# A change to a kernel

A Trainium2 kernel in raw Bass for eight cores. Each change is traced through the code before it is run; then its result is given, and at the end why.

## The inputs

From the reference program:

~~~python
D_MODEL = 2048
BATCH = 2
SEQ = 8192
DEPTH = 1
DEC_BATCH = 128
DEC_SEQ = 4
PAST_LEN = 16384
PAGE_SIZE = 128
HEAD_DIM = 64
N_HEADS = D_MODEL // (2 * HEAD_DIM)
N_KV_HEADS = 4
GROUP = N_HEADS // N_KV_HEADS
ATT_W = N_HEADS * HEAD_DIM
KV_W = N_KV_HEADS * HEAD_DIM
WINDOW = 128
BLOCK = WINDOW
D_CONV = D_MODEL // 2
CONV_W = 31
N_BRANCH = 2
D_FF = 4 * D_MODEL
IN_W = ATT_W + 2 * KV_W + 2 * D_CONV + N_BRANCH * D_MODEL
EPS = 1e-6
NEG = -1e30
ATTN_SCALE = HEAD_DIM ** -0.5
kernel_name = "hybrid_swa_sink_conformer_gated_decode_step"
def setup_inputs(seed: int = 0) -> dict:
    key = jax.random.key(seed)
    ks = jax.random.split(key, 24)
    f32 = jnp.float32
    def nrm(k, shape, scale):
        return jax.random.normal(k, shape, f32) * scale
    return {
        "x_prompt": nrm(ks[0], (BATCH, SEQ, D_MODEL), 1.0),
        "x_sample": nrm(ks[1], (DEC_BATCH, DEC_SEQ, D_MODEL), 1.0),
        "cache_k": nrm(ks[2], (DEPTH, DEC_BATCH, WINDOW, N_KV_HEADS, HEAD_DIM), 1.0),
        "cache_v": nrm(ks[3], (DEPTH, DEC_BATCH, WINDOW, N_KV_HEADS, HEAD_DIM), 1.0),
        "state_conv": nrm(ks[4], (DEPTH, DEC_BATCH, CONV_W - 1, D_CONV), 0.5),
        "norm1_g": 1.0 + nrm(ks[5], (DEPTH, D_MODEL), 0.02),
        "w_in": nrm(ks[6], (DEPTH, D_MODEL, IN_W), D_MODEL ** -0.5),
        "b_gate": nrm(ks[7], (DEPTH, N_BRANCH * D_MODEL), 0.01),
        "sink": nrm(ks[8], (DEPTH, N_HEADS), 0.5),
        "w_attn_o": nrm(ks[9], (DEPTH, ATT_W, D_MODEL), ATT_W ** -0.5),
        "conv_w": nrm(ks[10], (DEPTH, CONV_W, D_CONV), CONV_W ** -0.5),
        "conv_b": nrm(ks[11], (DEPTH, D_CONV), 0.01),
        "cln_g": 1.0 + nrm(ks[12], (DEPTH, D_CONV), 0.02),
        "cln_b": nrm(ks[13], (DEPTH, D_CONV), 0.01),
        "w_conv_o": nrm(ks[14], (DEPTH, D_CONV, D_MODEL), D_CONV ** -0.5),
        "w_out": nrm(ks[15], (DEPTH, D_MODEL, D_MODEL), D_MODEL ** -0.5),
        "norm2_g": 1.0 + nrm(ks[16], (DEPTH, D_MODEL), 0.02),
        "w_up": nrm(ks[17], (DEPTH, D_MODEL, D_FF), D_MODEL ** -0.5),
        "w_down": nrm(ks[18], (DEPTH, D_FF, D_MODEL), D_FF ** -0.5),
        "norm_f_g": 1.0 + nrm(ks[19], (D_MODEL,), 0.02),
    }
~~~

## The kernel

This version passes the check below. Parts that the changes do not touch are left out, as marked.

~~~python
import numpy as np
from contextlib import ExitStack
import concourse.bass as bass
import concourse.mybir as mybir
from concourse.bass_utils import run_bass_kernel_spmd
F32 = mybir.dt.float32
BF16 = mybir.dt.bfloat16
AF = mybir.ActivationFunctionType
ALU = mybir.AluOpType
AX = mybir.AxisListType
D = 2048
IN_W = 7680
DFF = 8192
EPS = 1e-6
NEG = 1e30
SCALE = 0.125
NCORES = 8
NTOK = 2112
GROUPS = [dict(nb=5, b0=0, halo=128, samp=0), dict(nb=6, b0=5, halo=0, samp=0), dict(nb=5, b0=11, halo=0, samp=64)]
TMAX = 768
V_G1, V_G2, V_GF, V_BG, V_CB, V_LG, V_LB, V_SK, V_SS, V_N = 0, 16, 32, 48, 80, 88, 96, 104, 120, 121
class Prog:
    ENG = ["pe", "act", "dve", "pool", "sp"]
    def __init__(self, nc, es):
        self.nc, self.es = nc, es
        self.streams = {e: [] for e in self.ENG}
        self.semh = {}
        self.cnt = {}
        self.seen = {e: {} for e in self.ENG}
        self.res = {}
        self.regions = {}
        for e in self.ENG:
            self._sem("e_" + e)
    def _sem(self, name):
        if name not in self.semh:
            self.semh[name] = self.es.enter_context(self.nc.semaphore(name))
            self.cnt[name] = 0
        return self.semh[name]
    def _r(self, k):
        if k not in self.res:
            self.res[k] = [{}, {}]
        return self.res[k]
    @staticmethod
    def _merge(d, s):
        for k, v in s.items():
            if d.get(k, 0) < v:
                d[k] = v
    def _deps(self, eng, reads, writes):
        deps = {}
        for k in reads:
# ... lines 51 to 57 left out
        for s, v in deps.items():
# ... lines 59 to 62 left out
            self.seen[eng][s] = v
            waits.append((s, v))
        return waits
    def _commit(self, me, reads, writes):
        for k in reads:
            self._merge(self._r(k)[1], me)
        for k in writes:
            r = self._r(k)
            r[0] = dict(me)
            r[1] = {}
    def do(self, eng, name, reads=(), writes=(), inc=True, **kw):
        waits = self._deps(eng, reads, writes)
        my = "e_" + eng
        val = self.cnt[my] + 1
        if inc:
            self.cnt[my] = val
        self._commit({my: val}, reads, writes)
        self.streams[eng].append((waits, (name, (), kw), (my, 1) if inc else None))
    def dmas(self, q, pairs, reads=(), writes=(), sem="d_misc"):
        self._sem(sem)
        waits = self._deps(q, reads, writes)
        prev = self.cnt[sem]
        if prev > 0 and self.seen[q].get(sem, 0) < prev:
            self.seen[q][sem] = prev
            waits.append((sem, prev))
        for out, in_ in pairs:
            self.cnt[sem] += 16
            self.streams[q].append((waits, ("dma_start", (), dict(out=out, in_=in_)), (sem, 16)))
            waits = []
        self._commit({sem: self.cnt[sem]}, reads, writes)
    def place(self, region, entries):
        old = self.regions.get(region, [])
        for k, lo, hi in entries:
            deps = {}
            for k2, lo2, hi2 in old:
                if lo2 < hi and lo < hi2:
                    r = self._r(k2)
                    self._merge(deps, r[0])
                    self._merge(deps, r[1])
            self._merge(self._r(k)[1], deps)
        kept = [o for o in old if not any(lo <= o[1] and o[2] <= hi for _, lo, hi in entries)]
        self.regions[region] = list(entries) + kept
    def emit(self):
        nc = self.nc
        fin = [(s, v) for s, v in self.cnt.items() if v > 0]
        self.streams["sp"].append((fin, None, None))
        with nc.Block() as block:
            def run(engobj, name):
                for waits, fn, inc in self.streams[name]:
                    for s, v in waits:
                        engobj.wait_ge(self.semh[s], v)
                    if fn is None:
                        continue
                    ins = getattr(engobj, fn[0])(*fn[1], **fn[2])
                    if inc is not None:
                        ins.then_inc(self.semh[inc[0]], inc[1])
            @block.tensor
            def _(e):
                run(e, "pe")
            @block.scalar
            def _(e):
                run(e, "act")
            @block.vector
            def _(e):
                run(e, "dve")
            @block.gpsimd
            def _(e):
                run(e, "pool")
            @block.sync
            def _(e):
                run(e, "sp")
def build():
    nc = bass.Bass("TRN2", target_bir_lowering=False)
    es = ExitStack()
    with es:
        def din(name, shape, dt=F32):
            return nc.dram_tensor(name, list(shape), dt, kind="ExternalInput").ap()
        def dout(name, shape, dt=F32):
            return nc.dram_tensor(name, list(shape), dt, kind="ExternalOutput").ap()
# ... lines 142 to 152 left out
        wdx = din("wdx", [8, 128, 32, 32])
# ... lines 154 to 167 left out
        uscr = nc.dram_tensor("uscr", [3, 8, 128, 800], BF16, kind="Internal").ap()
        sscr = nc.dram_tensor("sscr", [8, 128, 560], BF16, kind="Internal").ap()
        def sb(name, shape, dt):
            return es.enter_context(nc.sbuf_tensor(name, list(shape), dt))
        N_ = sb("N", [128, 16 * TMAX], BF16)
        R2 = sb("R2", [128, 16 * TMAX], F32)
        MIX = sb("MIX", [128, 12800], BF16)
        GT = sb("GT", [128, 6400], F32)
        wsl = [sb(f"w{i}", [128, 16, 512], BF16) for i in range(3)]
        TMP = sb("TMP", [128, 2304], F32)
        AT = sb("AT", [128, 4128], BF16)
        PTn = [sb(f"PTn{i}", [128, 128], BF16) for i in range(2)]
        ring = [sb(f"ring{i}", [128, 384], F32) for i in range(2)]
        wd = [sb(f"wd{i}", [128, 32, 32], BF16) for i in range(2)]
# ... lines 182 to 186 left out
        onesC = sb("onesC", [128, 128], F32)
# ... lines 188 to 194 left out
        ps = [es.enter_context(nc.psum_tensor(f"ps{i}", [128, 512], F32)) for i in range(8)]
        P = Prog(nc, es)
        do, dmas, place = P.do, P.dmas, P.place
        nf = N_[:, :]
        r2f = R2[:, :]
        r2b = R2[:, :].bitcast(BF16)
        mxb = MIX[:, :]
# ... lines 202 to 204 left out
        tf = TMP[:, :]
        Pb = [AT[:, i * 520:(i + 1) * 520].rearrange("p (g c) -> p g c", g=4) for i in range(4)]
        PT = [AT[:, 2080 + i * 1024:2080 + (i + 1) * 1024] for i in range(2)]
        atf = AT[:, :].bitcast(F32)
        seq = {}
        def nxt(name, n):
            seq[name] = (seq.get(name, -1) + 1) % n
            return seq[name]
        rings = {"d": list(range(8)), "S": [4, 5], "T": [6], "O": [7], "C": [4, 5, 6, 7]}
        def bank(r):
            return rings[r][nxt("bank" + r, len(rings[r]))]
        def dense_banks(n):
            rings["d"] = list(range(n))
        slabs = []
        slab_at = [0, 0]
        def load_slab():
            i = slab_at[0]
            slab_at[0] += 1
            prefetch(i + 3)
            return i % 3
        def prefetch(n):
            while slab_at[1] < min(n, len(slabs)):
                j = slab_at[1]
                slab_at[1] += 1
                dmas("pool", [(wsl[j % 3][:, :, :], slabs[j])], reads=slab_dep.pop(j, []), writes=[f"w{j % 3}"], sem=f"d_w{j % 3}")
        slab_dep = {}
        def cols(w, c0, r0=0):
            return w[r0:r0 + 2048, c0:c0 + 512].rearrange("(k p) c -> p k c", p=128)
        def dense(s, m, n, rhs, rk, nk=16, k0=0):
            b = bank("d")
            for kc in range(nk):
                do("pe", "matmul", [f"w{s}"] + rk(kc), [f"ps{b}"], inc=(kc == nk - 1), out=ps[b][:, 0:n],
                   lhsT=wsl[s][:, k0 + kc, m * 128:(m + 1) * 128], rhs=rhs(kc), start=(kc == 0), stop=(kc == nk - 1))
            return b
        def run(main, side=None, per=1.0):
            credit = 0.0
            for _ in main:
                credit += per
                while side is not None and credit >= 1.0:
                    credit -= 1.0
                    if next(side, "end") == "end":
                        side = None
            return side
        def drain(g):
            if g is not None:
                for _ in g:
                    pass
# ... lines 252 to 256 left out
        def consts():
            dmas("pool", [(msk[:, :, :], masks[:, :, :]), (smk[:, :], smask[:, :]), (idb[:, :], ident[:, :])],
                 writes=["msk"], sem="d_msk")
            do("dve", "tensor_scalar", ["vec"], ["cst"], out=hvec[:, :], in0=vec[:, V_LG:V_LG + 16], scalar1=0.5,
               scalar2=None, op0=ALU.mult)
            do("dve", "tensor_scalar", ["vec"], ["cst"], out=hbg[:, :], in0=vec[:, V_BG:V_BG + 32], scalar1=0.5,
               scalar2=None, op0=ALU.mult)
            do("dve", "tensor_scalar", ["vec"], ["cst"], out=nsk[:, :], in0=vec[:, V_SK:V_SK + 17], scalar1=-1.0,
               scalar2=None, op0=ALU.mult)
        class Grp:
            pass
        def mk(g):
            G = Grp()
# ... lines 270 to 291 left out
            def view(name, nk, c):
                nonlocal o
                v = r2b[:, o:o + nk * c].rearrange("p (k c) -> p k c", c=c)
                G.lay[name] = (2 * o, 2 * c)
                o += nk * c
                return v
# ... lines 298 to 311 left out
        def nk_(G, c0, n):
            return [f"nT{i}" for i, (t0, w, _) in enumerate(G.tiles) if t0 < c0 + n and c0 < t0 + w]
        def phase1(G):
# ... lines 315 to 323 left out
            def xv(i):
                xi, w = i % 3, G.tiles[i][1]
                return f"x{xi}", mxf[:, xi * 2048:xi * 2048 + 16 * w].rearrange("p (k t) -> p k t", k=16)
            def load(i):
                k, x = xv(i)
                src = G.tiles[i][2]
                dmas("sp", [(x, xf[src] if src is not None else xsf[:, :, :])], writes=[k], sem="d_" + k)
# ... lines 331 to 343 left out
            def back(i):
                k, x = xv(i)
                t0, w, _ = G.tiles[i]
                S = ring[i % 2][:, 0:w]
# ... lines 348 to 374 left out
        def ucols(G):
            lo = G.HL - 32 if G.HL else 0
            W = G.T - lo
            return lo, W, [(lo, W // 2), (lo + W // 2, W // 2)], gtf[:, 0:4 * W].rearrange("p (m c) -> p m c", c=W)
        def ua_stage(G, hf):
            lo, W, cs, uat = ucols(G)
            if hf == 0:
                place("GATES", [(f"ua{m}", m * W * 4, (m + 1) * W * 4) for m in range(4)])
            s = load_slab()
            for m in range(4):
                for c0, n in cs:
                    b = dense(s, m, n, lambda kc: G.nT[:, kc, c0:c0 + n], lambda kc: nk_(G, c0, n))
                    do("act", "activation", [f"ps{b}"], [f"ua{m}"], out=uat[:, m, c0 - lo:c0 - lo + n], in_=ps[b][:, 0:n],
                       func=AF.Copy, scale=0.5)
                    yield
        def ub_stage(G, hf):
            lo, W, cs, uat = ucols(G)
            ut = gtf[:, 3200:3200 + 768].rearrange("p (k c) -> p k c", c=96)
            s = load_slab()
            if hf == 0:
                uo, us = G.lay["u"]
                place("R2", [(f"uT{c}", uo + c * us, uo + (c + 1) * us) for c in range(8)])
                if not G.HL:
                    do("act", "copy", ["cuT"], [f"uT{c}" for c in range(8)], out=G.uT[:, :, 0:32], in_=cuT[:, :, :])
                if G.SA:
                    bo, bs = G.lay["b"]
                    place("R2", [(f"ub{c}", bo + c * bs, bo + (c + 1) * bs) for c in range(8)] + [("ubs", bo, bo + 8 * bs)])
                    dmas("pool", [(G.ub[:, :, 0:31, :], stf[:, :, :, :])], writes=["ubs"], sem="d_ubs")
            for m in range(4):
                ch = hf * 4 + m
                for c0, n in cs:
                    b = dense(s, m, n, lambda kc: G.nT[:, kc, c0:c0 + n], lambda kc: nk_(G, c0, n))
                    ri = nxt("ring", 2)
                    do("act", "activation", [f"ps{b}"], [f"ring{ri}"], out=ring[ri][:, 0:n], in_=ps[b][:, 0:n],
                       func=AF.Tanh, scale=0.5)
                    def glu(out, a, e, wk):
                        do("dve", "scalar_tensor_tensor", [f"ring{ri}", f"ua{m}"], [wk], out=out, in0=ring[ri][:, a - c0:e - c0],
                           scalar=1.0, in1=uat[:, m, a - lo:e - lo], op0=ALU.add, op1=ALU.mult)
                    e = min(c0 + n, G.HL + G.TP)
                    glu(G.uT[:, ch, c0 - G.HL + 32:e - G.HL + 32], c0, e, f"uT{ch}")
                    if G.SA and c0 + n == G.T:
                        t0 = G.HL + G.TP
                        glu(G.ub[:, ch, 31:35, :].rearrange("p r b -> p (r b)"), t0, G.T, f"ub{ch}")
                        glu(ut[:, ch, :], G.T - 96, G.T, "tail")
                    yield
            hs = slice(hf * 4, hf * 4 + 4)
            dmas("sp", [(uscr[G.g, hs, :, 0:G.UW].rearrange("k p c -> p k c"), G.uT[:, hs, :])],
                 reads=[f"uT{c}" for c in range(hf * 4, hf * 4 + 4)], writes=[f"us{hf}"], sem=f"d_us{hf}")
            if G.SA:
                dmas("sp", [(sscr[hs].rearrange("k p c -> p k c"), G.ub[:, hs, :, :].rearrange("p k r b -> p k (r b)"))],
                     reads=["ubs"] + [f"ub{c}" for c in range(hf * 4, hf * 4 + 4)], writes=[f"ss{hf}"], sem=f"d_ss{hf}")
            if hf == 1:
                if G.SA:
                    dmas("sp", [(u_o[:, :, :], ut)], reads=["tail"], sem="d_o2")
                if not G.last:
                    do("act", "copy", [f"uT{c}" for c in range(8)], ["cuT"], out=cuT[:, :, :], in_=G.uT[:, :, G.TP:G.TP + 32])
        def kv_stage(G):
# ... lines 432 to 439 left out
            if G.SA:
                place("GATES", [("tail", 12800, 19456)])
                place("MIX", [("KcT", 0, 8192), ("vcb", 8192, 16384), ("vs8", 16384, 20480), ("qc", 20480, 21504)])
                dmas("pool", [(mxb[:, 0:4096].rearrange("p (a b w) -> p a b w", a=2, b=16), kcf[:, :, :, :])], writes=["KcT"],
                     sem="d_kc")
                dmas("pool", [(mxb[:, 4096:8192].rearrange("p (b c) -> p b c", c=256), cv.rearrange("b w c -> w b c"))],
                     writes=["vcb"], sem="d_vc")
            lo = 0 if G.HL else 128
            if not G.HL:
                do("act", "copy", ["ckT"], ["kT"], out=G.kT[:, :, 0:128], in_=ckT[:, :, :])
                do("act", "copy", ["cvt"], ["v0"], out=G.vt[:, 0, :], in_=cvt[:, :])
            cs = [(0, G.T // 2), (G.T // 2, G.T // 2)]
            for m in range(2):
                for c0, n in cs:
                    b = dense(s, m, n, lambda kc: G.nT[:, kc, c0:c0 + n], lambda kc: nk_(G, c0, n))
                    do("act", "activation", [f"ps{b}"], ["kT"], out=G.kT[:, m, lo + c0:lo + c0 + n], in_=ps[b][:, 0:n], func=AF.Copy)
                    if G.SA and c0 + n == G.T:
                        do("act", "activation", [f"ps{b}"], ["tail"], out=kst[:, m, :], in_=ps[b][:, n - 192:n], func=AF.Copy)
                    yield
            for t0, w, src in G.tiles:
                b = bank("d")
                vi = t0 // 128 + (0 if G.HL else 1)
                for kc in range(16):
                    do("pe", "matmul", [f"w{s}"] + nk_(G, t0, w), [f"ps{b}"], inc=(kc == 15), out=ps[b][0:w, 0:256],
                       lhsT=G.nT[:, kc, t0:t0 + w], rhs=wsl[s][:, kc, 256:512], start=(kc == 0), stop=(kc == 15))
                do("dve", "tensor_copy", [f"ps{b}"], [f"v{vi}"], out=G.vt[0:w, vi, :], in_=ps[b][0:w, 0:256])
                if G.SA and vi >= G.nb:
                    do("dve", "tensor_copy", [f"ps{b}"], ["tail"], out=(vst if w == 128 else vst2)[0:w, :], in_=ps[b][0:w, 0:256])
                yield
            if G.SA:
                dmas("sp", [(k_o[:, :, :], kst), (v_o[:, :], vst), (vs_o[:, :], vst2[0:64, :])], reads=["tail"], sem="d_o3")
            if not G.last:
                do("act", "copy", ["kT"], ["ckT"], out=ckT[:, :, :], in_=G.kT[:, :, G.TP:G.TP + 128])
                do("act", "copy", [f"v{G.nb}"], ["cvt"], out=cvt[:, :], in_=G.vt[:, G.nb, :])
        def q_stage(G, hf):
            qo, qs = G.lay["q"]
            nbk = G.nb + (1 if G.SA else 0)
            place("R2", [(f"q{hf}_{i}", qo + hf * 4 * qs, qo + (hf + 1) * 4 * qs) for i in range(nbk)])
            s = load_slab()
            for m in range(4):
                for c0, n in G.ch:
                    b = dense(s, m, n, lambda kc: G.nT[:, kc, G.HL + c0:G.HL + c0 + n], lambda kc: nk_(G, G.HL + c0, n))
                    do("dve", "tensor_scalar", [f"ps{b}"], [f"q{hf}_{i}" for i in range(c0 // 128, (c0 + n + 127) // 128)],
                       out=G.qT[:, hf * 4 + m, c0:c0 + n], in0=ps[b][:, 0:n], scalar1=-SCALE, scalar2=None, op0=ALU.mult)
                    yield
        def conv_stage(G):
            def load_wd(ch):
                dmas("pool", [(wd[ch % 2][:, :, :], wdx[ch])], writes=[f"wd{ch % 2}"], sem=f"d_wd{ch % 2}")
            load_wd(0)
            load_wd(1)
            yield
            L = G.TP + 28
            size = (4 * L + (2048 if G.SA else 0)) * 2
            nb = min(4, 25600 // size)
            place("MIX", [(f"X{i}", i * size, (i + 1) * size) for i in range(nb)])
            X, XS = [], []
            for i in range(nb):
                o = i * size // 2
                X.append(mxb[:, o:o + 4 * L].rearrange("p (g c) -> p g c", c=L))
                XS.append(mxb[:, o + 4 * L:o + 4 * L + 2048].rearrange("p (g r b) -> p g r b", g=4, b=16) if G.SA else None)
            def load_x(ch):
                i = ch % nb
                W = 800
                pairs = []
                for tap in range(4):
                    src = uscr[G.g, ch].rearrange("(g c) w -> c g w", c=32)[:, :, 1 + tap:1 + tap + L]
                    pairs.append((X[i][32 * tap:32 * tap + 32, :, :], src))
                    if G.SA:
                        src = sscr[ch].rearrange("(g c) w -> c g w", c=32)[:, :, 16 * tap:16 * tap + 512]
                        pairs.append((XS[i][32 * tap:32 * tap + 32, :, :, :].rearrange("p g r b -> p g (r b)"), src))
                dmas("sp", pairs, reads=[f"us{ch // 4}"] + ([f"ss{ch // 4}"] if G.SA else []), writes=[f"X{i}"], sem=f"d_X{i}")
            for ch in range(nb):
                load_x(ch)
            xl = nb
            yield
            place("TMP", [("S1", 0, 3072), ("S2", 3072, 6144), ("cq0", 6144, 7680), ("cq1", 7680, 9216)])
            S1, S2, cq = tf[:, 0:G.NM], tf[:, 768:768 + G.NM], tf[:, 1536:1536 + G.NM]
            so, ss = G.lay["s"]
            place("R2", [(f"s{c}", so + c * ss, so + (c + 1) * ss) for c in range(8)])
            for ch in range(8):
                i, wi = ch % nb, ch % 2
                segs = [(c0, n, X[i], c0) for c0, n in G.pch] + ([(G.TP, 64, None, 0)] if G.SA else [])
                bs = []
                for c0, n, xx, o in segs:
                    b = bank("C")
                    bs.append(b)
                    for s in range(8):
                        for g in range(4):
                            rhs = xx[:, g, o + 4 * s:o + 4 * s + n] if xx is not None else XS[i][:, g, 4 * s:4 * s + 4, :]
                            do("pe", "matmul", [f"X{i}", f"wd{wi}"], [f"ps{b}"], inc=(s == 7 and g == 3),
                               out=ps[b][32 * g:32 * g + 32, 0:n], lhsT=wd[wi][:, g * 8 + s, :], rhs=rhs,
                               start=(s == 0), stop=(s == 7))
                if xl < 8:
                    load_x(xl)
                    xl += 1
                if ch + 2 < 8:
                    load_wd(ch + 2)
                lo, hi = ch * 4 * G.NM, (ch + 1) * 4 * G.NM
                place("R2", [(f"c{ch}", lo, hi)])
                for (c0, n, xx, o), b in zip(segs, bs):
                    do("act", "activation", [f"ps{b}", "vec"], [f"c{ch}"], out=G.c[:, ch, c0:c0 + n], in_=ps[b][:, 0:n],
                       func=AF.Identity, bias=vec[:, V_CB + ch:V_CB + ch + 1])
                yield
                if ch == 0:
                    do("act", "activation", ["c0"], ["S2"], out=S2, in_=G.c[:, 0, :], func=AF.Square)
                else:
                    do("act", "activation", [f"c{ch}"], ["cq0", "cq1"], out=cq, in_=G.c[:, ch, :], func=AF.Square)
                    do("pool", "tensor_tensor", [f"c{ch}"] + (["S1"] if ch > 1 else ["c0"]), ["S1"], out=S1,
                       in0=(S1 if ch > 1 else G.c[:, 0, :]), in1=G.c[:, ch, :], op=ALU.add)
                    do("pool", "tensor_tensor", ["cq0", "cq1", "S2"], ["S2"], out=S2, in0=S2, in1=cq, op=ALU.add)
                yield
            bM, bQ = [], []
            for c0, n in G.ch:
                for src, key, lst in ((S1, "S1", bM), (S2, "S2", bQ)):
                    b = bank("C")
                    do("pe", "matmul", ["ones", key], [f"ps{b}"], out=ps[b][:, 0:n], lhsT=onesC[:, :], rhs=src[:, c0:c0 + n],
                       start=True, stop=True)
                    lst.append(b)
            yield
            place("TMP", [("M0", 0, 4 * G.ch[0][1]), ("M1", 4 * G.ch[1][0], 4 * G.NM), ("L0", 3072, 3072 + 4 * G.ch[0][1]),
                          ("L1", 3072 + 4 * G.ch[1][0], 3072 + 4 * G.NM)])
            for x, (c0, n) in enumerate(G.ch):
                q = tf[:, 1536 + 384 * x:1536 + 384 * x + n]
                M, R = S1[:, c0:c0 + n], S2[:, c0:c0 + n]
                do("act", "activation", [f"ps{bM[x]}"], [f"M{x}"], out=M, in_=ps[bM[x]][:, 0:n], func=AF.Copy)
                do("dve", "tensor_tensor", [f"M{x}"], [f"cq{x}"], out=q, in0=M, in1=M, op=ALU.mult)
                do("dve", "tensor_tensor", [f"cq{x}", f"ps{bQ[x]}"], [f"L{x}"], out=R, in0=ps[bQ[x]][:, 0:n], in1=q, op=ALU.subtract)
                do("act", "activation", [f"L{x}"], [f"L{x}"], out=R, in_=R, func=AF.Sqrt, bias=EPS)
                do("dve", "reciprocal", [f"L{x}"], [f"L{x}"], out=R, in_=R)
            yield
            for ch in range(8):
                for x, (c0, n) in enumerate(G.ch):
                    c = G.c[:, ch, c0:c0 + n]
                    q = tf[:, 1536 + 384 * x:1536 + 384 * x + n]
                    M, R = S1[:, c0:c0 + n], S2[:, c0:c0 + n]
                    k = f"c{ch}"
                    do("pool", "tensor_tensor", [k, f"M{x}"], [f"e{ch}{x}"], out=c, in0=c, in1=M, op=ALU.subtract)
                    do("dve", "tensor_tensor", [f"e{ch}{x}", f"L{x}"], [f"e{ch}{x}"], out=c, in0=c, in1=R, op=ALU.mult)
                    do("act", "activation", [f"e{ch}{x}", "cst"], [f"e{ch}{x}"], out=c, in_=c, func=AF.Identity,
                       scale=hvec[:, ch:ch + 1], bias=hvec[:, 8 + ch:9 + ch])
                    do("act", "activation", [f"e{ch}{x}"], [f"cq{x}"], out=q, in_=c, func=AF.Tanh)
                    do("dve", "scalar_tensor_tensor", [f"e{ch}{x}", f"cq{x}"], [f"s{ch}"], out=G.sT[:, ch, c0:c0 + n], in0=q,
                       scalar=1.0, in1=c, op0=ALU.add, op1=ALU.mult)
                    yield
        def att_stage(G):
            place("AT", [(f"P{i}_{g}", i * 1040, (i + 1) * 1040) for i in range(4) for g in range(4)]
                  + [(f"PT{i}", 4160 + i * 2048, 4160 + (i + 1) * 2048) for i in range(2)])
            place("TMP", [(f"sp{i}", i * 2064, (i + 1) * 2064) for i in range(2)])
            Sp = [tf[:, i * 516:(i + 1) * 516].rearrange("p (g c) -> p g c", c=129) for i in range(2)]
            Sps = [tf[:, i * 516:i * 516 + 265] for i in range(2)]
            mpv = msk[:, 0, :].bitcast(mybir.dt.int16).unsqueeze(1).broadcast_to([128, 4, 128])
            mad = msk[:, 3, :].unsqueeze(1).broadcast_to([128, 4, 128])
            mkq = msk[:, 1:3, :].unsqueeze(2).broadcast_to([128, 2, 4, 128])
            psb = [p[:, :].bitcast(BF16) for p in ps]
            if G.SA:
                qc = mxb[:, 10240:10752].rearrange("p (a q g t b) -> p a q g t b", a=2, q=8, g=4, t=4)
                qcf = mxb[:, 10240:10752].rearrange("p (a q m) -> p a q m", a=2, q=8)
                KcT = mxb[:, 0:4096].rearrange("p (a b w) -> p a b w", a=2, b=16)
                vcb = mxb[:, 4096:8192].rearrange("p (b c) -> p b c", c=256)
                vs8 = mxb[:, 8192:10240].rearrange("p (q c) -> p q c", c=256)
                do("dve", "memset", [], ["vs8"], ap=vs8, constant=0.0)
                vn = G.vt[:, G.nb + 1, :]
                dmas("sp", [(vs8[t * 2 + bb:t * 2 + bb + 1, :, :], vn[t * 16 + bb:t * 16 + bb + 15:2, :])
                            for t in range(4) for bb in range(2)],
                     reads=[f"v{G.nb + 1}"], writes=["vs8"], sem="d_vs8")
                qS = G.qT[:, :, G.TP:G.TP + 64].rearrange("p k (t q b) -> p k t q b", t=4, q=8)
                kS = G.kT[:, :, 128 + G.TP:128 + G.TP + 64].rearrange("p k (t q b) -> p k t q b", t=4, q=8)
            def make_qc():
                for a in range(2):
                    for g in range(4):
                        do("dve", "tensor_copy", [f"q{a}_{G.nb}"], ["qc"], out=qc[:, a, :, g, :, :],
                           in_=qS[:, a * 4 + g, :, :, :].rearrange("p t q b -> p q t b"))
            ev = [0]
            def evac(rd, wr, out, in_):
                ev[0] += 1
                if ev[0] % 2:
                    do("act", "activation", rd, wr, out=out, in_=in_, func=AF.Copy)
                else:
                    do("dve", "tensor_copy", rd, wr, out=out, in_=in_)
            class Unit:
                def __init__(self, k, i, a, hh):
                    self.k, self.i, self.a, self.hh = k, i, a, hh
                    self.s2, self.s3 = k % 2, k % 4
                    self.kv = 2 * a + hh
                    self.hs = slice(hh * 64, hh * 64 + 64)
                def S(self):
                    i, a, s2, s3, hs = self.i, self.a, self.s2, self.s3, self.hs
                    sp = Sp[s2][:, :, 0:128]
                    do("pool", "tensor_copy", ["cst"], [f"sp{s2}"], out=Sp[s2][:, :, 128], in_=nsk[:, self.kv * 4:self.kv * 4 + 4])
                    bb = [bank("S"), bank("S")]
                    for blk in (1, 0):
# ... lines 631 to 645 left out
                def N(self):
                    s3 = self.s3
                    do("dve", "reciprocal", [f"dn{s3}"], [f"rd{s3}"], out=sm[:, 2, s3, :], in_=sm[:, 1, s3, :])
                    do("pool", "tensor_tensor", [f"rd{s3}"] + [f"P{s3}_{g}" for g in range(4)], [f"P{s3}_{g}" for g in range(4)],
                       out=Pb[s3][:, :, 0:128], in0=Pb[s3][:, :, 0:128], in1=sm[:, 2, s3, :].unsqueeze(2).broadcast_to([128, 4, 128]),
                       op=ALU.mult)
                def Tr(self):
                    s2, s3 = self.s2, self.s3
                    b = bank("T")
                    for g in range(4):
                        do("pe", "transpose", [f"P{s3}_{g}", "msk"], [f"ps{b}"], inc=(g == 3), out=psb[b][:, g * 128:g * 128 + 128],
                           in_=Pb[s3][:, g, 0:128], identity=idb[:, :])
                    do("dve", "tensor_tensor", [f"ps{b}", "msk"], [f"PT{s2}"],
                       out=PT[s2].rearrange("p (b g q) -> p b g q", b=2, g=4),
                       in0=psb[b][:, 0:512].rearrange("p (g q) -> p g q", g=4).unsqueeze(1).broadcast_to([128, 2, 4, 128]),
                       in1=mkq, op=ALU.mult)
# ... lines 662 to 674 left out
                def __init__(self, k, p):
                    self.k, self.p = k, p
                    self.s2, self.s3 = k % 2, k % 4
# ... lines 678 to 699 left out
                def N(self):
                    s3 = self.s3
                    Pf = Pb[s3][:, :, :].rearrange("p a b -> p (a b)")[:, 0:264]
                    do("dve", "reciprocal", [f"dn{s3}"], [f"rd{s3}"], out=sm[:, 2, s3, 0:1], in_=sm[:, 1, s3, 0:1])
                    do("dve", "tensor_scalar", [f"rd{s3}", f"P{s3}_0"], [f"P{s3}_0"], out=Pf, in0=Pf,
                       scalar1=sm[:, 2, s3, 0:1], scalar2=None, op0=ALU.mult)
                def Tr(self):
                    s2, s3 = self.s2, self.s3
                    b = bank("T")
                    Pf = Pb[s3][:, :, :].rearrange("p a b -> p (a b)")
                    for j in range(3):
                        w = 128 if j < 2 else 8
                        do("pe", "transpose", [f"P{s3}_0", "msk"], [f"ps{b}"], inc=(j == 2), out=psb[b][0:w, j * 128:j * 128 + 128],
                           in_=Pf[:, j * 128:j * 128 + w], identity=idb[:, :])
                    do("act", "activation", [f"ps{b}"], [f"PT{s2}"], out=PT[s2][:, 0:256], in_=psb[b][:, 0:256], func=AF.Copy)
                    do("act", "activation", [f"ps{b}"], [f"PTn{s2}"], out=PTn[s2][0:8, :], in_=psb[b][0:8, 256:384], func=AF.Copy)
# ... lines 716 to 750 left out
        def tA_(G):
            return gtf[:, 0:4 * G.NM].rearrange("p (m c) -> p m c", c=G.NM)
        def G1_(G):
            return gtf[:, 3200:3200 + 4 * G.NM].rearrange("p (m c) -> p m c", c=G.NM)
        def gate_stage(G, cb, which):
            dst = (tA_(G), G1_(G))[which]
            key = ("tA", "gB")[which]
            if cb == 0:
                place("GATES", [(f"{key}{m}", which * 12800 + m * 4 * G.NM, which * 12800 + (m + 1) * 4 * G.NM) for m in range(4)])
            s = load_slab()
            for m in range(4):
                jj = which * 16 + cb * 4 + m
                for c0, n in G.ch:
                    b = dense(s, m, n, lambda kc: G.nT[:, kc, G.HL + c0:G.HL + c0 + n], lambda kc: nk_(G, G.HL + c0, n))
                    do("act", "activation", [f"ps{b}", "cst"], [f"{key}{m}"], out=dst[:, m, c0:c0 + n], in_=ps[b][:, 0:n],
                       func=AF.Tanh, scale=0.5, bias=hbg[:, jj:jj + 1])
                    yield
        def ao_part(G, s, cb, m, c0, n):
            tA = tA_(G)
            qk = [[f"q{a}_{i}" for i in range(c0 // 128, (c0 + n + 127) // 128)] for a in range(2)]
            b = dense(s, m, n, lambda kc: G.qT[:, kc, c0:c0 + n], lambda kc: qk[kc // 4], nk=8)
            do("dve", "scalar_tensor_tensor", [f"tA{m}", f"ps{b}"], [f"tA{m}"], out=tA[:, m, c0:c0 + n],
               in0=tA[:, m, c0:c0 + n], scalar=1.0, in1=ps[b][:, 0:n], op0=ALU.add, op1=ALU.mult)
        def co_part(G, s, cb, m, c0, n):
            tA, G1 = tA_(G), G1_(G)
            jj = cb * 4 + m
            b = dense(s, m, n, lambda kc: G.sT[:, kc, c0:c0 + n], lambda kc: [f"s{kc}"], nk=8, k0=8)
            do("dve", "scalar_tensor_tensor", [f"gB{m}", f"ps{b}"], [f"gB{m}"], out=G1[:, m, c0:c0 + n],
               in0=G1[:, m, c0:c0 + n], scalar=1.0, in1=ps[b][:, 0:n], op0=ALU.add, op1=ALU.mult)
            do("dve", "tensor_tensor", [f"gB{m}", f"tA{m}"], [f"mix{jj}"], out=G.mix[:, jj, c0:c0 + n],
               in0=G1[:, m, c0:c0 + n], in1=tA[:, m, c0:c0 + n], op=ALU.add)
        def mix_stage(G, cb, side=None):
            s = load_slab()
            if cb == 0:
                for m in range(4):
                    for c0, n in G.ch:
                        ao_part(G, s, cb, m, c0, n)
                        yield
                drain(side)
                place("MIX", [(f"mix{j}", j * 2 * G.NM, (j + 1) * 2 * G.NM) for j in range(16)])
            for m in range(4):
                for c0, n in G.ch:
                    if cb:
                        ao_part(G, s, cb, m, c0, n)
                    co_part(G, s, cb, m, c0, n)
                    yield
        def stat_views(G):
            return tf[:, 0:G.NM], tf[:, 768:768 + G.NM]
        def acc_stat(G, src, rk, c, first, dn=False):
            c0, n = G.ch[c]
            S, _ = stat_views(G)
            if first:
                do("act", "activation", [rk], [f"nS{c}"], out=S[:, c0:c0 + n], in_=src, func=AF.Square)
                return
            i = nxt("nq", 2)
            eng = "dve" if dn and c else "pool"
            q = tf[:, 1536 + 384 * i:1536 + 384 * i + n]
            do("act", "activation", [rk], [f"nq{i}"], out=q, in_=src, func=AF.Square)
            do(eng, "tensor_tensor", [f"nq{i}", f"nS{c}"], [f"nS{c}"], out=S[:, c0:c0 + n], in0=S[:, c0:c0 + n], in1=q, op=ALU.add)
        def fin_stat(G, c):
            c0, n = G.ch[c]
            S, R = stat_views(G)
            b = bank("d")
            do("pe", "matmul", ["ones", f"nS{c}"], [f"ps{b}"], out=ps[b][:, 0:n], lhsT=onesD[:, :], rhs=S[:, c0:c0 + n],
               start=True, stop=True)
            do("act", "activation", [f"ps{b}"], [f"nR{c}"], out=R[:, c0:c0 + n], in_=ps[b][:, 0:n], func=AF.Sqrt, bias=EPS)
            do("dve", "reciprocal", [f"nR{c}"], [f"nR{c}"], out=R[:, c0:c0 + n], in_=R[:, c0:c0 + n])
        def place_stat(G):
            place("TMP", [("nS0", 0, 4 * G.ch[0][1]), ("nS1", 4 * G.ch[1][0], 4 * G.NM), ("nR0", 3072, 3072 + 4 * G.ch[0][1]),
                          ("nR1", 3072 + 4 * G.ch[1][0], 3072 + 4 * G.NM), ("nq0", 6144, 7680), ("nq1", 7680, 9216)])
# ... lines 821 to 827 left out
            def load_res(m):
                dmas("sp", [(xr[m % 8], xm[m, :, G.off:G.off + G.NM])], writes=[f"xr{m % 8}"], sem=f"d_xr{m % 8}")
# ... lines 830 to 846 left out
        def up_stage(G, fb):
# ... lines 848 to 850 left out
            _, R = stat_views(G)
# ... lines 852 to 894 left out
        def store_y(G, m, k, c0, n):
            dmas("sp", [(yT[m:m + k, :, G.off + c0:G.off + c0 + n].rearrange("k p c -> p k c"), G.h[:, m:m + k, c0:c0 + n])],
                 reads=[f"h{j}_{c}" for j in range(m, m + k) for c in range(2) if c * G.NM // 2 < c0 + n and c0 <= c * G.NM // 2],
                 sem=f"d_y{nxt('y', 8)}")
        def fin_rows(G, c, m0, m1):
            _, R = stat_views(G)
            c0, n = G.ch[c]
            for m in range(m0, m1):
                hv = G.h[:, m, c0:c0 + n]
                do("dve", "tensor_tensor", [f"h{m}_{c}", f"nR{c}"], [f"h{m}_{c}"], out=hv, in0=hv, in1=R[:, c0:c0 + n], op=ALU.mult)
                if m % 4 == 3 and (m < 12 or c == 0):
                    store_y(G, m - 3, 4, c0, n)
                elif m > 11 and m % 2 == 1 and c == 1:
                    store_y(G, m - 1, 2, c0, n)
        def fin_stage(G):
            _, R = stat_views(G)
            for c in range(2):
                fin_stat(G, c)
            yield
            for m in range(16):
                for c, (c0, n) in enumerate(G.ch):
                    hv = G.h[:, m, c0:c0 + n]
                    do("dve", "scalar_tensor_tensor", [f"h{m}_{c}", f"nR{c}", "vec"], [f"h{m}_{c}"], out=hv, in0=hv,
                       scalar=vec[:, V_GF + m:V_GF + m + 1], in1=R[:, c0:c0 + n], op0=ALU.mult, op1=ALU.mult)
                if m % 2 == 1:
                    store_y(G, m - 1, 2, 0, G.NM)
                yield
        Gs = [mk(g) for g in range(len(GROUPS))]
        for G in Gs:
            slabs += [cols(w_in, c) for c in (1536, 1024, 0, 512, 2560, 2048, 3072)]
# ... lines 925 to 931 left out
        ph = phase1(Gs[0])
        next(ph)
        prefetch(1)
        next(ph)
        prefetch(2)
        drain(ph)
        consts()
        fin = None
        for G in Gs:
            drain(run(ua_stage(G, 0), fin, 3))
            run(kv_stage(G))
            run(q_stage(G, 0))
            dense_banks(4)
            conv = conv_stage(G)
            next(conv)
            att = att_stage(G)
            na = 4 * G.nb + 4 + (8 if G.SA else 0)
            for st_ in (q_stage(G, 1), ub_stage(G, 0), ua_stage(G, 1), ub_stage(G, 1)):
                att = run(st_, att, na / 32 + 0.001)
            if not G.SA:
                next(conv)
            drain(att)
            if G.SA:
                next(conv)
            conv = run(gate_stage(G, 0, 0), conv, 1.75)
            conv = run(gate_stage(G, 0, 1), conv, 1.75)
            for _ in mix_stage(G, 0, conv):
                if conv is not None and next(conv, "end") == "end":
                    conv = None
            dense_banks(8)
            for cb in range(1, 4):
                run(gate_stage(G, cb, 0))
                run(gate_stage(G, cb, 1))
                run(mix_stage(G, cb))
            run(out_stage(G))
            up, dn = (lambda f: run(up_stage(G, f))), (lambda f: run(dn_stage(G, f)))
            up(0)
            up(1)
            if G.g == 0:
                dmas("sp", [(ksn[:, :, :], ck[:, 4:128, :])], sem="d_o1")
            if G.g == 1:
                dmas("sp", [(vsn[:, :, :], cv[:, 4:128, :]), (csn[:, :, :], st[:, 4:30, :])], sem="d_o1")
            dn(0)
            up(2)
            dn(1)
            up(3)
            dn(2)
            drain(run(dn_stage(G, 3), phase1(Gs[G.g + 1]) if not G.last else None, 0.5))
            fin = fin_stage(G)
        fin_stat(Gs[-1], 1)
        fin_rows(Gs[-1], 1, 0, 16)
        assert slab_at[0] == len(slabs)
        P.emit()
    return nc
# ... lines 986 to 1005 left out
    wdx = np.zeros((8, 4, 32, 4, 8, 32), np.float32)
    for co in range(32):
        wdx[:, :, co, :, :, co] = cwp[:, :, :, :, co].transpose(2, 1, 3, 0)
    wdx = wdx.reshape(8, 128, 32, 32)
# ... lines 1010 to 1018 left out
    cc, cn = np.arange(256)[None, :], np.arange(8)[None, :]
# ... lines 1020 to 1081 left out
~~~

## The check

Each version is built for the chip and then run in the instruction-level simulator with its race detector on. The run must end, and the outputs must be finite and agree with the reference within bounds. A version can fail by a data race, a semaphore race, a deadlock, NaN or inf, wrong values, a read of memory that it has not written, or a refusal by the build. The simulator fills memory that was never written with NaN and refuses most reads of bytes that still belong to an earlier tile.

## Change 1, to the kernel above

~~~diff
--- before.py
+++ after.py
@@ -483,41 +483,52 @@
                        out=G.qT[:, hf * 4 + m, c0:c0 + n], in0=ps[b][:, 0:n], scalar1=-SCALE, scalar2=None, op0=ALU.mult)
                     yield
         def conv_stage(G):
-            def load_wd(ch):
-                dmas("pool", [(wd[ch % 2][:, :, :], wdx[ch])], writes=[f"wd{ch % 2}"], sem=f"d_wd{ch % 2}")
-            load_wd(0)
-            load_wd(1)
+            def load_wd(ch, key):
+                dmas("pool", [(wd[ch % 2][:, :, :], wdx[ch])], writes=[key], sem=f"d_{key}")
+            load_wd(0, "wd0")
+            load_wd(1, "wd1")
             yield
             L = G.TP + 28
             size = (4 * L + (2048 if G.SA else 0)) * 2
-            nb = min(4, 25600 // size)
-            place("MIX", [(f"X{i}", i * size, (i + 1) * size) for i in range(nb)])
+            so, ss = G.lay["s"]
+            homes = [(mxb, "MIX", i * size) for i in range(25600 // size)]
+            if G.SA:
+                homes = [(r2b, "R2", so)] + homes
+            homes = homes[:4]
+            nb = len(homes)
             X, XS = [], []
-            for i in range(nb):
-                o = i * size // 2
-                X.append(mxb[:, o:o + 4 * L].rearrange("p (g c) -> p g c", c=L))
-                XS.append(mxb[:, o + 4 * L:o + 4 * L + 2048].rearrange("p (g r b) -> p g r b", g=4, b=16) if G.SA else None)
+            for i, (buf, reg, at) in enumerate(homes):
+                o = at // 2
+                X.append(buf[:, o:o + 4 * L].rearrange("p (g c) -> p g c", c=L))
+                XS.append(buf[:, o + 4 * L:o + 4 * L + 2048].rearrange("p (g c) -> p g c", g=4) if G.SA else None)
+            for reg in ("MIX", "R2"):
+                ent = [(f"X{i}", at, at + size) for i, (_, r_, at) in enumerate(homes) if r_ == reg]
+                if ent:
+                    place(reg, ent)
             def load_x(ch):
                 i = ch % nb
-                W = 800
                 pairs = []
                 for tap in range(4):
                     src = uscr[G.g, ch].rearrange("(g c) w -> c g w", c=32)[:, :, 1 + tap:1 + tap + L]
                     pairs.append((X[i][32 * tap:32 * tap + 32, :, :], src))
                     if G.SA:
                         src = sscr[ch].rearrange("(g c) w -> c g w", c=32)[:, :, 16 * tap:16 * tap + 512]
-                        pairs.append((XS[i][32 * tap:32 * tap + 32, :, :, :].rearrange("p g r b -> p g (r b)"), src))
+                        pairs.append((XS[i][32 * tap:32 * tap + 32, :, :], src))
                 dmas("sp", pairs, reads=[f"us{ch // 4}"] + ([f"ss{ch // 4}"] if G.SA else []), writes=[f"X{i}"], sem=f"d_X{i}")
             for ch in range(nb):
                 load_x(ch)
             xl = nb
             yield
-            place("TMP", [("S1", 0, 3072), ("S2", 3072, 6144), ("cq0", 6144, 7680), ("cq1", 7680, 9216)])
-            S1, S2, cq = tf[:, 0:G.NM], tf[:, 768:768 + G.NM], tf[:, 1536:1536 + G.NM]
-            so, ss = G.lay["s"]
-            place("R2", [(f"s{c}", so + c * ss, so + (c + 1) * ss) for c in range(8)])
+            place("AT", [("wdm", 0, 8192)])
+            wm = AT[:, 0:4096].rearrange("p (k a b) -> p k a b", k=4, a=32)
+            dmas("pool", [(wm, wdx[2:6].rearrange("k p a b -> p k a b"))], writes=["wdm"], sem="d_wdm")
+            place("TMP", [("S10", 0, 4 * G.ch[0][1]), ("S11", 4 * G.ch[1][0], 4 * G.NM), ("S20", 3072, 3072 + 4 * G.ch[0][1]),
+                          ("S21", 3072 + 4 * G.ch[1][0], 3072 + 4 * G.NM), ("cq0", 6144, 7680), ("cq1", 7680, 9216)])
+            S1, S2 = tf[:, 0:G.NM], tf[:, 768:768 + G.NM]
+            cq = [tf[:, 1536 + 384 * x:1536 + 384 * x + n] for x, (c0, n) in enumerate(G.ch)]
             for ch in range(8):
-                i, wi = ch % nb, ch % 2
+                i = ch % nb
+                wk, wv = (f"wd{ch % 2}", wd[ch % 2][:, :, :]) if ch < 2 or ch > 5 else ("wdm", wm[:, ch - 2, :, :])
                 segs = [(c0, n, X[i], c0) for c0, n in G.pch] + ([(G.TP, 64, None, 0)] if G.SA else [])
                 bs = []
                 for c0, n, xx, o in segs:
@@ -525,61 +536,73 @@
                     bs.append(b)
                     for s in range(8):
                         for g in range(4):
-                            rhs = xx[:, g, o + 4 * s:o + 4 * s + n] if xx is not None else XS[i][:, g, 4 * s:4 * s + 4, :]
-                            do("pe", "matmul", [f"X{i}", f"wd{wi}"], [f"ps{b}"], inc=(s == 7 and g == 3),
-                               out=ps[b][32 * g:32 * g + 32, 0:n], lhsT=wd[wi][:, g * 8 + s, :], rhs=rhs,
+                            rhs = xx[:, g, o + 4 * s:o + 4 * s + n] if xx is not None else XS[i][:, g, 64 * s:64 * s + 64]
+                            do("pe", "matmul", [f"X{i}", wk], [f"ps{b}"], inc=(s == 7 and g == 3),
+                               out=ps[b][32 * g:32 * g + 32, 0:n], lhsT=wv[:, g * 8 + s, :], rhs=rhs,
                                start=(s == 0), stop=(s == 7))
                 if xl < 8:
                     load_x(xl)
                     xl += 1
-                if ch + 2 < 8:
-                    load_wd(ch + 2)
+                if ch < 2:
+                    load_wd(ch + 6, wk)
                 lo, hi = ch * 4 * G.NM, (ch + 1) * 4 * G.NM
                 place("R2", [(f"c{ch}", lo, hi)])
                 for (c0, n, xx, o), b in zip(segs, bs):
                     do("act", "activation", [f"ps{b}", "vec"], [f"c{ch}"], out=G.c[:, ch, c0:c0 + n], in_=ps[b][:, 0:n],
                        func=AF.Identity, bias=vec[:, V_CB + ch:V_CB + ch + 1])
-                yield
-                if ch == 0:
-                    do("act", "activation", ["c0"], ["S2"], out=S2, in_=G.c[:, 0, :], func=AF.Square)
-                else:
-                    do("act", "activation", [f"c{ch}"], ["cq0", "cq1"], out=cq, in_=G.c[:, ch, :], func=AF.Square)
-                    do("pool", "tensor_tensor", [f"c{ch}"] + (["S1"] if ch > 1 else ["c0"]), ["S1"], out=S1,
-                       in0=(S1 if ch > 1 else G.c[:, 0, :]), in1=G.c[:, ch, :], op=ALU.add)
-                    do("pool", "tensor_tensor", ["cq0", "cq1", "S2"], ["S2"], out=S2, in0=S2, in1=cq, op=ALU.add)
+                for x, (c0, n) in enumerate(G.ch):
+                    c, s1, s2 = G.c[:, ch, c0:c0 + n], S1[:, c0:c0 + n], S2[:, c0:c0 + n]
+                    if ch == 0:
+                        do("act", "activation", ["c0"], [f"S2{x}"], out=s2, in_=c, func=AF.Square)
+                        continue
+                    do("act", "activation", [f"c{ch}"], [f"cq{x}"], out=cq[x], in_=c, func=AF.Square)
+                    do("dve", "tensor_tensor", [f"c{ch}", f"S1{x}" if ch > 1 else "c0"], [f"S1{x}"], out=s1,
+                       in0=s1 if ch > 1 else G.c[:, 0, c0:c0 + n], in1=c, op=ALU.add)
+                    do("pool", "tensor_tensor", [f"cq{x}", f"S2{x}"], [f"S2{x}"], out=s2, in0=s2, in1=cq[x], op=ALU.add)
                 yield
             bM, bQ = [], []
-            for c0, n in G.ch:
+            for x, (c0, n) in enumerate(G.ch):
                 for src, key, lst in ((S1, "S1", bM), (S2, "S2", bQ)):
                     b = bank("C")
-                    do("pe", "matmul", ["ones", key], [f"ps{b}"], out=ps[b][:, 0:n], lhsT=onesC[:, :], rhs=src[:, c0:c0 + n],
+                    do("pe", "matmul", ["ones", f"{key}{x}"], [f"ps{b}"], out=ps[b][:, 0:n], lhsT=onesC[:, :], rhs=src[:, c0:c0 + n],
                        start=True, stop=True)
                     lst.append(b)
+            for x, (c0, n) in enumerate(G.ch):
+                M, R = S1[:, c0:c0 + n], S2[:, c0:c0 + n]
+                do("act", "activation", [f"ps{bM[x]}"], [f"S1{x}"], out=M, in_=ps[bM[x]][:, 0:n], func=AF.Copy)
+                do("dve", "scalar_tensor_tensor", [f"S1{x}"], [f"cq{x}"], out=cq[x], in0=M, scalar=-1.0, in1=M, op0=ALU.mult, op1=ALU.mult)
+                do("dve", "scalar_tensor_tensor", [f"cq{x}", f"ps{bQ[x]}"], [f"S2{x}"], out=R, in0=ps[bQ[x]][:, 0:n], scalar=EPS,
+                   in1=cq[x], op0=ALU.add, op1=ALU.add)
+                do("pool", "tensor_scalar", [f"S2{x}"], [f"S2{x}"], out=R, in0=R, scalar1=EPS, scalar2=-0.5, op0=ALU.max, op1=ALU.pow)
+            dense_banks(8)
             yield
-            place("TMP", [("M0", 0, 4 * G.ch[0][1]), ("M1", 4 * G.ch[1][0], 4 * G.NM), ("L0", 3072, 3072 + 4 * G.ch[0][1]),
-                          ("L1", 3072 + 4 * G.ch[1][0], 3072 + 4 * G.NM)])
-            for x, (c0, n) in enumerate(G.ch):
-                q = tf[:, 1536 + 384 * x:1536 + 384 * x + n]
-                M, R = S1[:, c0:c0 + n], S2[:, c0:c0 + n]
-                do("act", "activation", [f"ps{bM[x]}"], [f"M{x}"], out=M, in_=ps[bM[x]][:, 0:n], func=AF.Copy)
-                do("dve", "tensor_tensor", [f"M{x}"], [f"cq{x}"], out=q, in0=M, in1=M, op=ALU.mult)
-                do("dve", "tensor_tensor", [f"cq{x}", f"ps{bQ[x]}"], [f"L{x}"], out=R, in0=ps[bQ[x]][:, 0:n], in1=q, op=ALU.subtract)
-                do("act", "activation", [f"L{x}"], [f"L{x}"], out=R, in_=R, func=AF.Sqrt, bias=EPS)
-                do("dve", "reciprocal", [f"L{x}"], [f"L{x}"], out=R, in_=R)
-            yield
-            for ch in range(8):
-                for x, (c0, n) in enumerate(G.ch):
+            place("R2", [(f"s{c}", so + c * ss, so + (c + 1) * ss) for c in range(8)])
+            units = [(ch, x) for ch in range(8) for x in range(2)]
+            for t in range(len(units) + 3):
+                if t < len(units):
+                    ch, x = units[t]
+                    c0, n = G.ch[x]
                     c = G.c[:, ch, c0:c0 + n]
-                    q = tf[:, 1536 + 384 * x:1536 + 384 * x + n]
-                    M, R = S1[:, c0:c0 + n], S2[:, c0:c0 + n]
-                    k = f"c{ch}"
-                    do("pool", "tensor_tensor", [k, f"M{x}"], [f"e{ch}{x}"], out=c, in0=c, in1=M, op=ALU.subtract)
-                    do("dve", "tensor_tensor", [f"e{ch}{x}", f"L{x}"], [f"e{ch}{x}"], out=c, in0=c, in1=R, op=ALU.mult)
+                    do("pool", "tensor_tensor", [f"c{ch}", f"S1{x}"], [f"e{ch}{x}"], out=c, in0=c, in1=S1[:, c0:c0 + n], op=ALU.subtract)
+                if 0 <= t - 1 < len(units):
+                    ch, x = units[t - 1]
+                    c0, n = G.ch[x]
+                    c = G.c[:, ch, c0:c0 + n]
+                    do("dve", "tensor_tensor", [f"e{ch}{x}", f"S2{x}"], [f"e{ch}{x}"], out=c, in0=c, in1=S2[:, c0:c0 + n], op=ALU.mult)
+                if 0 <= t - 2 < len(units):
+                    ch, x = units[t - 2]
+                    c0, n = G.ch[x]
+                    c = G.c[:, ch, c0:c0 + n]
                     do("act", "activation", [f"e{ch}{x}", "cst"], [f"e{ch}{x}"], out=c, in_=c, func=AF.Identity,
                        scale=hvec[:, ch:ch + 1], bias=hvec[:, 8 + ch:9 + ch])
-                    do("act", "activation", [f"e{ch}{x}"], [f"cq{x}"], out=q, in_=c, func=AF.Tanh)
-                    do("dve", "scalar_tensor_tensor", [f"e{ch}{x}", f"cq{x}"], [f"s{ch}"], out=G.sT[:, ch, c0:c0 + n], in0=q,
+                    do("act", "activation", [f"e{ch}{x}"], [f"cq{x}"], out=cq[x], in_=c, func=AF.Tanh)
+                if 0 <= t - 3 < len(units):
+                    ch, x = units[t - 3]
+                    c0, n = G.ch[x]
+                    c = G.c[:, ch, c0:c0 + n]
+                    do("dve", "scalar_tensor_tensor", [f"e{ch}{x}", f"cq{x}"], [f"s{ch}"], out=G.sT[:, ch, c0:c0 + n], in0=cq[x],
                        scalar=1.0, in1=c, op0=ALU.add, op1=ALU.mult)
+                if t % 2:
                     yield
         def att_stage(G):
             place("AT", [(f"P{i}_{g}", i * 1040, (i + 1) * 1040) for i in range(4) for g in range(4)]
@@ -946,19 +969,16 @@
             next(conv)
             att = att_stage(G)
             na = 4 * G.nb + 4 + (8 if G.SA else 0)
-            for st_ in (q_stage(G, 1), ub_stage(G, 0), ua_stage(G, 1), ub_stage(G, 1)):
+            for j, st_ in enumerate((q_stage(G, 1), ub_stage(G, 0), ua_stage(G, 1), ub_stage(G, 1))):
+                if j == 3:
+                    next(conv)
                 att = run(st_, att, na / 32 + 0.001)
-            if not G.SA:
-                next(conv)
             drain(att)
-            if G.SA:
-                next(conv)
-            conv = run(gate_stage(G, 0, 0), conv, 1.75)
-            conv = run(gate_stage(G, 0, 1), conv, 1.75)
+            conv = run(gate_stage(G, 0, 0), conv, 1.001)
+            conv = run(gate_stage(G, 0, 1), conv, 1.001)
             for _ in mix_stage(G, 0, conv):
                 if conv is not None and next(conv, "end") == "end":
                     conv = None
-            dense_banks(8)
             for cb in range(1, 4):
                 run(gate_stage(G, cb, 0))
                 run(gate_stage(G, cb, 1))
~~~

### Trace

1. The diff, in order.
 - `load_wd` takes a key. `wd0`/`wd1` hold channels 0, 1, then 6, 7.
 - X slots get `homes`. The sample group adds one in R2 at `so`, and XS loses its r,b dims.
 - `AT` becomes `wdm`, the weights of channels 2 to 5.
 - TMP stats split into S10, S11, S20, S21.
 - The matmul rhs and weight views change.
 - S1 sums move from pool to DVE, and Sqrt plus reciprocal becomes a pool `max`/`pow`.
 - `dense_banks(8)` moves into conv. The `s` placement moves later.
 - Normalisation becomes a four-deep pipeline.
 - The second `next(conv)` moves to j == 3 for all groups, and the rates change.

2. Weights. At ch=0 `wk` is wd0, and `load_wd(6, "wd0")` writes `wd[6 % 2]`, which is wd[0]. At ch=1, channel 7 goes to wd[1]. Both follow that channel's matmuls, which read the key, so the write waits for them. Channels 2 to 5 use `wm[:, ch - 2]`, indices 0 to 3. Channels 6 and 7 satisfy `ch > 5` and return to wd. No channel lacks weights.

3. `wdm` needs 4·32·32·2 = 8192 bytes, and AT has 4128·2 = 8256. It is placed on the third `next(conv)`, inside the gate run after `drain(att)`. All P and PT readers have been issued, and `place` merges their counts. The DMA casts F32 to BF16, which the Trainium skill ties to the GpSimd queue. It is on "pool". Source and destination both have shape [128,4,32,32], with partitions in dim 0.

4. X slots. Group 0 has L = 668 and size 5344, so 25600//5344 = 4. Group 1 has L = 796, size 6368, 4 slots, end 25472. The sample group has size (2672+2048)·2 = 9440, so two MIX slots (0 to 9440, 9440 to 18880) plus R2. That gives nb = 3. Channel 0 uses R2, 1 and 2 use MIX, 3 uses R2 again, and 7 uses slot 1.

5. Are the first loads backed by data at j == 3? `ub_stage(G, 0)` at j == 1 issued the `us0` and `ss0` stores. The first load_x calls cover channels 0..3 at most, all with ch // 4 == 0. Channels 4 to 7 load in the third block or later, after `ub_stage(G, 1)`. Every read has a writer under its name.

6. Is R2 at `so` free at j == 3, with attention and ub_stage(1) still going? The layout is partly left out. For the sample group: u = 8·672·2 = 10752, b = 8·560·2 = 8960, kT = 2·832·2 = 3328, v = 7·512 = 3584, q = 11264, s = 8·704·2 = 11264. The sum is 49152, exactly R2's 16·768·4. These can therefore be disjoint, with c (22528 bytes from 0) over the dead ones. X0 needs 9440 of 11264. Overlap is not shown. The later `place` of s picks up X0's readers, and channel 6, its last user, is issued before it.

7. MIX in the sample group: X1 covers KcT and part of vcb, and X2 covers the rest of vcb and part of vs8. Do attention units issued after the placement still read them? Such reads would wait only for the KcT or vcb write, and X1's DMA would be unordered with them. na = 20+4+8 = 32, at 1.001 per yield. Three stages of eight yields give 24 attention steps before the placement. Make_qc needs q1, finished after step 8. Ten a=0 units could come first, then eight sample units k=10..17, which with the pipeline depth of four end near step 21. Were the samples last, units 20 to 27 would run into the placement. The scheduling lines are left out, so the order is not settled. The removed `if G.SA` guard is a warning. The choice of j == 3, when `us0` is ready at j == 2, fits samples in the middle.

8. For the other groups attention does not touch MIX in the printed lines. X loads overwrite phase-1 tiles or old mix entries, whose readers `place` collects.

9. Sample rhs: the old rows 4s..4s+3 of 16 are elements 64s..64s+63, the same as `64 * s:64 * s + 64`. At s=7 it ends at 512, inside one g. Output is 64 columns as before.

10. Stats. S10 is bytes 0..4·n0 and S11 follows. S2 is at 3072 and cq at 6144 and 7680. ch=0 writes S2{x} by Square. ch=1 forms S1{x} from c0 + c1. At ch=7 both keys feed the ones matmuls. Four banks 4, 5, 6, 7 take them. Copying M over S1{x} waits for the matmul read, since a write waits on recorded readers.

11. Signs: cq = (M·−1)·M = −M². Then R = (Q + EPS) − M², clamped at EPS, to the power −0.5. That equals the old 1/sqrt(var+EPS), and a nonpositive base cannot reach `pow`. Operands: DVE reads one PSUM tensor, and pool reads SBUF only, as PSUM is barred to it. The Trainium skill does not say whether pool takes `pow`.

12. `dense_banks(8)` is called after the last bank("C"). The C banks' evacuations are already issued under ps keys, so a dense matmul in bank 4 waits. Attention, which used S, T and O, is drained. Conv always reaches this line because mix_stage drains it before placing mix.

13. Pipeline: units (0,0),(0,1),(1,0)... At t=2, ACT scales and tanhs unit 0. At t=3, ACT writes cq1 for unit 1, and then DVE reads cq0 of unit 0. At t=4, ACT writes cq0, after unit 0's read at t=3. At t=18, unit 15 ends. Each stage of a unit is linked by e{ch}{x}. Pool's first write reads c{ch}, so it waits for the evacuation and, through S1{x}, for M. The DVE multiply reads S2{x}, written by pool's pow.

14. s is placed before units write it, and co_part reads s only after `drain(side)`. The MIX placement for mix also follows the drain, so X readers are recorded.

15. Weighing: weights, stats, banks and the pipeline close. The riskiest access is X1's DMA over KcT in the sample group at j == 3. It is closed for issued readers by `self._merge(self._r(k)[1], deps)`, and for later ones only by a unit order not printed. The 24-step count can finish the samples. No printed line shows a failure, so a pass is forecast, with a data race there as the alternative.

Verdict before the run: it passes the check (chance of passing: 59 in 100).

### Result

The version was refused by the build.

~~~text
AssertionError: tensor_scalar on nc.gpsimd: op0=max and op1=pow must each be one of bypass, add, subtract, mult, max, min, is_equal, is_gt, is_ge, is_le, is_lt, the Pool engine's TENSOR_SCALAR op set (neuron-cc: NCC_IXCG966 "Instruction engine check failed (Pool)"; a bit-vector op pair is a Vector-engine-only form there, NCC_IBIR766). not_equal and the bit-vector ops run on nc.vector.tensor_scalar; divide, pow, mod and abs_max on neither engine's tensor_scalar
  line 1004, in build: P.emit()
  line 128, in emit: @block.gpsimd
  line 130, in _: run(e, "pool")
  line 116, in run: ins = getattr(engobj, fn[0])(*fn[1], **fn[2])
~~~

## Trying a fix

The message refuses a `tensor_scalar` issued on the Pool engine with `op0=max` and `op1=pow`. `max` is in its list and `pow` is not, and it adds that neither engine's `tensor_scalar` takes `pow`. The only printed call with that pair is the last `do` of change 1's statistics loop, on key `S2{x}`; `do` merely records it, so the refusal comes in `emit`, through `run(e, "pool")`. Step 11 left this legality open. Moving the call to DVE would not cure it. A repair can supply the clamp at `EPS` and then 1/sqrt without `pow`. The earlier kernel's ACT `Sqrt` and DVE `reciprocal` do that. `EPS` is already added in the preceding instruction, so `Sqrt` must not receive `bias=EPS` again. No other printed line uses `pow`.

~~~diff
--- before.py
+++ after.py
@@ -574,5 +574,7 @@
                 do("dve", "scalar_tensor_tensor", [f"cq{x}", f"ps{bQ[x]}"], [f"S2{x}"], out=R, in0=ps[bQ[x]][:, 0:n], scalar=EPS,
                    in1=cq[x], op0=ALU.add, op1=ALU.add)
-                do("pool", "tensor_scalar", [f"S2{x}"], [f"S2{x}"], out=R, in0=R, scalar1=EPS, scalar2=-0.5, op0=ALU.max, op1=ALU.pow)
+                do("dve", "tensor_scalar", [f"S2{x}"], [f"S2{x}"], out=R, in0=R, scalar1=EPS, scalar2=None, op0=ALU.max)
+                do("act", "activation", [f"S2{x}"], [f"S2{x}"], out=R, in_=R, func=AF.Sqrt)
+                do("dve", "reciprocal", [f"S2{x}"], [f"S2{x}"], out=R, in_=R)
             dense_banks(8)
             yield
~~~

All three instructions use forms the kernel already has, and each reads and writes `S2{x}`, so they are chained and the later multiply waits for the reciprocal. The clamp keeps the root's input at least `EPS`. No space is added. The main risk is one the refusal hid: at j == 3 the sample group's `X1` and `X2` take over `KcT`, `vcb` and part of `vs8`, and attention units issued afterwards would race. Their order is not printed, so a pass is only moderately likely. Chance of passing: 64 in 100.

The patched version passed the check.

The pass confirms that replacing the `pow` call cures the fault for the check, though the patched version was not run on a chip. No race was reported over `X1` and `X2`. "All three instructions use forms the kernel already has" is false: only the `reciprocal` form is printed there; `max`, and `Sqrt` without a bias, stand in none of its printed lines. Nor do its printed statistics lines clamp. The fused Pool step is given up; the clamp alone could stay on Pool.

## Why change 1 failed

Every op of a Pool `tensor_scalar` has to belong to the set that the builder accepts for that engine; the rule comes from the build's message. Before the change these lines met it by having no power op at all: the root was an ACT `Sqrt` with `bias=EPS`, followed by a DVE `reciprocal`.

On a chip. The build refuses this version, so no program exists and nothing reaches a chip.

The trace in hindsight. Step 11 stood on the faulty line and left open whether Pool takes `pow`. Step 15 then declared "weights, stats, banks and the pipeline close", so an open legality question was counted as closed. Checking the memory ("pool reads SBUF only") and the sign of the base settles neither the op nor the engine. Step 15's "No printed line shows a failure" is false, since the refused call is printed in the diff. Step 11's "That equals the old 1/sqrt(var+EPS)" holds only while the computed variance is not negative: below zero the new clamp gives `EPS`, and the old line had none.

The printed code gave the warning. The diff adds the only `ALU.pow` in the printed lines, and the only `tensor_scalar` on "pool". The passing kernel used `tensor_scalar` on "dve" with `mult`, and made the root by `Sqrt` and `reciprocal`. A new op and engine pair with no precedent should have ranked above the `X1` placement.

The doubt in step 7 about `X1` over `KcT` concerns lines that the patched version keeps, and that version passed. The slot, byte and yield counts in steps 3, 4, 6 and 7 recount correctly.

To carry over. When a change moves arithmetic to another engine or fuses it with a new ALU op, check each op against the set which that engine's instruction accepts. An unanswered legality question, here `pow` on a Pool `tensor_scalar`, stays open as a build risk in the final weighing.
